# A change to a kernel

A Trainium2 kernel in raw Bass. Each change is traced through the code before it is run; then its result is given, and at the end why.

## The inputs

From the reference program:

~~~python
D_MODEL = 2048
BATCH = 1
SEQ = 512
DEPTH = 1
GRID_W = 64
CTX_LEN = 256
EPS = 1e-6
N_MOD = 6
M_HEADS = 4
M_HEAD_DIM = 256
M_WIDTH = M_HEADS * M_HEAD_DIM
M_CHUNK = 64
M_GATES = 4 * M_HEADS
M_COLS = 4 * M_WIDTH + M_GATES
CV_WIDTH = D_MODEL - M_WIDTH
CV_KSIZE = 31
CV_COLS = 2 * CV_WIDTH
D_MIX = M_WIDTH + CV_WIDTH
N_COLS = M_COLS + CV_COLS
PEER_HEADS = 8
PEER_NKEYS = 128
PEER_EXPERTS = PEER_NKEYS * PEER_NKEYS
PEER_QDIM = 256
PEER_HALF = PEER_QDIM // 2
PEER_TOPK = 16
PEER_BLOCK = 128
kernel_name = 'hybrid_mlstm_conformer_peer_dit'
_drawn_inputs = setup_inputs
def setup_inputs(seed: int = 0) -> dict:
    key = jax.random.key(seed)
    ks = jax.random.split(key, 24)
    D = D_MODEL
    def nrm(k, shape, s):
        return jax.random.normal(k, shape, jnp.float32) * s
    gate_base = jnp.concatenate([jnp.zeros((M_HEADS,), jnp.float32), jnp.linspace(3.0, 6.0, M_HEADS, dtype=jnp.float32),
                                 jnp.zeros((M_HEADS,), jnp.float32), jnp.linspace(3.0, 6.0, M_HEADS, dtype=jnp.float32)])
    return {
        'x': nrm(ks[0], (BATCH, SEQ, D), 1.0),
        'c': nrm(ks[1], (BATCH, D), 1.0),
        'ctx': nrm(ks[2], (BATCH, CTX_LEN, D), 1.0),
        'c_ctx': nrm(ks[3], (D,), 1.0),
        'w_mod': nrm(ks[4], (DEPTH, D, N_MOD * D), 0.5 * D ** -0.5),
        'b_mod': nrm(ks[5], (DEPTH, N_MOD * D), 0.02),
        'g_mix': 1.0 + nrm(ks[6], (DEPTH, D), 0.02),
        'g_ffn': 1.0 + nrm(ks[7], (DEPTH, D), 0.02),
        'w_in': nrm(ks[8], (DEPTH, D, N_COLS), D ** -0.5),
        'b_gate': gate_base + nrm(ks[9], (DEPTH, M_GATES), 0.1),
        'g_mhn': 1.0 + nrm(ks[10], (DEPTH, M_WIDTH), 0.02),
        'conv_w': nrm(ks[11], (DEPTH, CV_KSIZE, CV_WIDTH), CV_KSIZE ** -0.5),
        'conv_b': nrm(ks[12], (DEPTH, CV_WIDTH), 0.02),
        'cn_g': 1.0 + nrm(ks[13], (DEPTH, CV_WIDTH), 0.02),
        'cn_b': nrm(ks[14], (DEPTH, CV_WIDTH), 0.02),
        'w_out': nrm(ks[15], (DEPTH, D_MIX, D), D_MIX ** -0.5),
        'w_query': nrm(ks[16], (DEPTH, D, PEER_HEADS * PEER_QDIM), D ** -0.5),
        'sub_keys': nrm(ks[17], (DEPTH, 2, PEER_NKEYS, PEER_HALF), PEER_HALF ** -0.5),
        'u_emb': nrm(ks[18], (DEPTH, PEER_EXPERTS, D), D ** -0.5),
        'v_emb': nrm(ks[19], (DEPTH, PEER_EXPERTS, D), 1.0),
        'g_final': 1.0 + nrm(ks[20], (D,), 0.02),
    }
def setup_inputs(seed=0):
    import zlib
    import numpy as np
    out = dict(_drawn_inputs(seed))
    spreads = {}
    factors = {'g_mix': 3.34,
     'g_mhn': 67.899,
     'conv_b': 4.159,
     'cn_g': 56.284,
     'cn_b': 60.404,
     'g_final': 23.435,
     'g_ffn': 11.752}
    for name, (base, spread) in spreads.items():
        noise = np.random.default_rng([zlib.crc32(name.encode()), seed]).standard_normal(out[name].shape)
        drawn = base * np.exp(spread * noise) if base else spread * noise
        out[name] = __import__('jax').numpy.asarray(drawn.astype(out[name].dtype))
    for name, factor in factors.items():
        out[name] = (out[name] * factor).astype(out[name].dtype)
    return out
~~~

## The kernel

This version passes the check below. Parts that the changes do not touch are left out, as marked.

~~~python
import concourse.bass as bass
from concourse import mybir
from contextlib import ExitStack
F32 = mybir.dt.float32
F32R = mybir.dt.float32r
BF16 = mybir.dt.bfloat16
U32 = mybir.dt.uint32
ALU = mybir.AluOpType
ACT = mybir.ActivationFunctionType
AX = mybir.AxisListType
P = 128
D = 2048
KT = D // P
T = 512
C = 256
L = T + C
LT, CT = T // P, C // P
NB = 512
QT = KT // 4
GRID_W, ROWS = 64, T // 64
EPS = 1e-6
# ... lines 22 to 26 left out
CW = D - MW
CTILES = CW // P
TAPS = 31
PADW = GRID_W + TAPS - 1
PH, NK, TOPK = 8, 128, 16
# ... lines 32 to 37 left out
JD = LT - 1
TD = JD * P
CHUNKS = TD // CHUNK
GROUP = 4
GROUPS = NK // GROUP
# ... lines 43 to 45 left out
PAIRED, KV_R, WO_R = 8, 32, 48
# ... lines 47 to 56 left out
def hybrid_layer(nc, x, c, ctx_in, c_ctx, w_mod, b_mod, g_mix, g_ffn, w_in, b_gate, g_mhn, conv_w, conv_b,
# ... lines 58 to 60 left out
    q_dram = nc.dram_tensor("q", [P, 8, T], F32)
    o_dram = nc.dram_tensor("sigmoid_o", [P, 8, T], F32)
    k_dram = nc.dram_tensor("k", [P, 8, L], F32)
# ... lines 64 to 67 left out
    with ExitStack() as ctx:
        def sem(name):
            return ctx.enter_context(nc.semaphore(name))
# ... lines 71 to 73 left out
        mean_w = region("mean_w", P)[:, :]
# ... lines 75 to 77 left out
        eps_col = region("eps_col", 1)[:, :]
# ... lines 79 to 85 left out
        with ExitStack() as mixer:
            low = region("low", 28696, mixer)
            top = region("top", 12312, mixer)
# ... lines 89 to 119 left out
        with ExitStack() as gather:
# ... lines 121 to 126 left out
            rows_c = region("rows_c", D, gather)[:, :]
        with ExitStack() as sweep:
            acc = region("acc", JD * D, sweep)[:, :].rearrange("p (j n) -> p j n", j=JD)
# ... lines 130 to 135 left out
            g_final_row = region("g_final_row", D, sweep)[:, :]
# ... lines 137 to 149 left out
        xT = low[:, 12288:24576].rearrange("p (k t) -> p k t", t=L)
        UPW = ROWS * PADW
        u_pad = top[:, 0:4 * UPW].rearrange("p (c r w) -> p c r w", r=ROWS, w=PADW)
# ... lines 153 to 159 stand in the diff
        glu = top[:, 8216:12312].rearrange("p (h c t) -> p h c t", h=2, t=T)
        ln_sq = top[:, 8216:12312].rearrange("p (f t) -> p f t", t=T)
        grow = [top[0:64, 8216 + i * L:8216 + (i + 1) * L] for i in range(5)] + [top[0:64, 3072:3840]]
        gates_in = grow[4][0:GATES, :]
        g_nat, e_nat = grow[3], grow[0][:, 0:T]
        scoreT = low[:, 0:3072].rearrange("p (s t) -> p s t", t=T)
        diag_arg = low[:, 3072:4096].rearrange("p (d s t) -> p d s t", d=2, t=P)
        qT = low[:, 4096:8192].rearrange("p (f t) -> p f t", t=T)
# ... lines 168 to 178 left out
        row_acc = [row_place, row_buf_b[:, 0, :], row_buf_b[:, 1, :], col_place[:, 0:NB]]
# ... lines 180 to 194 left out
        ga2_part = [small[:, i * NB:(i + 1) * NB] for i in range(3)] + [ga2_last]
# ... lines 196 to 199 left out
        pos_b = tiny[:, 576:672].bitcast(U32).rearrange("p (i h k) -> p i h k", i=JD, k=TOPK)
        match_b = [tiny[:, 672 + i * NB:672 + (i + 1) * NB].rearrange("p (h a c) -> p h a c", h=2, c=TOPK)
# ... lines 202 to 205 left out
        neuron_out = tiny[:, 1952:1952 + 2 * TD].rearrange("p (s t) -> p s t", s=2)
        def pair_sums(j, b):
            return B1[:, j * D + b * 4 * NK:j * D + (b + 1) * 4 * NK].rearrange("p (h a c) -> p h a c", h=2, c=TOPK)
# ... lines 209 to 215 stand in the diff
        ssq2, rms2, rstd2 = stat[:, 66:70], stat[:, 70:74], stat[:, 74:78]
        ssq3, rms3, rstd3 = stat[:, 78:82], stat[:, 82:86], stat[:, 86:90]
        consts_made = sem("consts_made")
# ... lines 219 to 234 left out
        wsplit_made = sem("wsplit_made")
        gate_split_made = sem("gate_split_made")
        kv_free = sem("kv_free")
        spill_stored = sem("spill_stored")
        ln_squared = sem("ln_squared")
        ln_std_made = sem("ln_std_made")
        gate_nat = sem("gate_nat")
        gate_clear = sem("gate_clear")
        gate_spread = sem("gate_spread")
        gate_turned = sem("gate_turned")
# ... lines 245 to 250 stand in the diff
        conv_hi = sem("conv_hi")
        conv_lo = sem("conv_lo")
        ht_hi = sem("ht_hi")
# ... lines 254 to 262 left out
        set_free = sem("set_free")
# ... lines 264 to 266 left out
        conv_step = sem("conv_step")
        pass_full = sem("pass_full")
# ... lines 269 to 289 left out
        mrow_stored = [sem(f"mrow_stored{b}") for b in range(2)]
# ... lines 291 to 338 left out
        a_split_made = sem("a_split_made")
        sum_free = sem("sum_free")
        sum_full = sem("sum_full")
# ... lines 342 to 348 stand in the diff
        y_step = sem("y_step")
        y_squared = sem("y_squared")
        y_rms = sem("y_rms")
        y_made = sem("y_made")
        out_stored = sem("out_stored")
        def weight_slot(r):
            return (w_hi if r < WO_R else wo_hi)[:, r % 2, :]
        def split_hi(act, r):
# ... lines 357 to 360 left out
            nc.scalar.activation(weight_slot(r).bitcast(F32R), ring[:, at, :, :].rearrange("p k n -> p (k n)"),
                                 ACT.Copy).then_inc(whi_made, 1)
        def split_lo(pool, r):
            at = ring_place(r)[0]
            pool.wait_ge(whi_made, r + 1)
            nc.gpsimd.tensor_tensor(ring_lo[:, at, :].bitcast(F32R), ring[:, at, :, :].rearrange("p k n -> p (k n)"),
                                    weight_slot(r), op=ALU.subtract).then_inc(wsplit_made, 1)
        block = ctx.enter_context(nc.Block())
        @block.sync
        def _(sp):
            def rows(w, q):
# ... lines 372 to 374 left out
            def load(at, src):
                sp.dma_start(ring[:, at, :, :], src).then_inc(quarter_full[at], 16)
# ... lines 377 to 388 left out
            with sp.Fori(1, 8) as b:
                for q in range(4):
                    sp.wait_ge(quarter_used, b * 4 + (q - 3))
                    sp.dma_start(ring[:, q, :, :], cols(w_mod, q, b * NB)).then_inc(quarter_full[q], 16)
# ... lines 393 to 396 left out
            def row_halves(r):
                b, q = r // 4, r % 4
                for h in range(2):
                    if r == 0:
                        sp.wait_ge(quarter_used, 32)
                    else:
                        sp.wait_ge(row_added, 4 * (r - 1) + 2 * (h + 1))
# ... lines 404 to 449 left out
            for r in range(U0):
# ... lines 451 to 454 left out
                else:
                    sp.wait_ge(split_made, 2 * (r - 3))
                    sp.dma_start(ring[:, q, :, :], cols(w_query, q, b * NB)).then_inc(quarter_full[q], 16)
# ... lines 458 to 485 left out
            for b in range(2):
                sp.wait_ge(neuron_stored[b], 16 * (NK // 2 - 8))
# ... lines 488 to 491 left out
            for b in range(2):
                sp.wait_ge(neuron_stored[b], 16 * (NK // 2))
# ... lines 494 to 498 left out
            with sp.Fori(1, GROUPS // 2 - 1) as i:
                sweep_loads(i)
            sweep_loads(GROUPS // 2 - 1, last=True)
            sp.wait_ge(a_split_made, GROUPS)
            sp.dma_start(x2_sparse[:, 0:1536], x2_dram[TD:T, 0:1536]).then_inc(x2s_loaded, 16)
            sp.dma_start(weigh[:, 1, 1, 0:512], x2_dram[TD:T, 1536:D]).then_inc(x2s_loaded, 16)
# ... lines 505 to 513 stand in the diff
            nc.gpsimd.memset(mask, 0.0).then_inc(consts_made, 1)
            nc.gpsimd.memset(mean_w, 1.0 / CW).then_inc(consts_made, 1)
            nc.gpsimd.memset(eps_col, EPS)
            nc.gpsimd.memset(one_col, 1.0)
# ... lines 518 to 528 left out
            nc.gpsimd.memset(top[:, 0:4 * UPW], 0.0).then_inc(upad_clear, 1)
            for kk in range(QT):
# ... lines 531 to 535 left out
                nc.gpsimd.tensor_tensor(ring_lo[:, 0, at].bitcast(F32R), ring[:, 0, kk, :], weight_slot(0)[:, at],
                                        op=ALU.subtract).then_inc(first_split if kk < QT - 1 else wsplit_made, 1)
            def glu_product(half, c, dst):
                nc.gpsimd.tensor_tensor(out=dst, in0=glu[:, 0, c, :].rearrange("p (r w) -> p r w", w=GRID_W),
                                        in1=glu[:, 1, c, :].rearrange("p (r w) -> p r w", w=GRID_W),
                                        op=ALU.mult).then_inc(glu_used, 1)
            for r in range(1, WO_R):
                split_lo(pool, r)
                if r == 9:
                    pool.wait_ge(set_free, 4)
                    pool.wait_ge(upad_clear, 1)
                    for c in range(4):
                        glu_product(0, c, u_pad[:, c, :, TAPS // 2:TAPS // 2 + GRID_W])
                        if c % 2:
                            pool.wait_ge(glu_used, c + 1)
                            pool.sem_inc(glu_done, 1)
                if r == 17:
                    pool.wait_ge(set_free, 6)
                    pool.wait_ge(conv_step, 2 * TAPS)
                    for c in range(4):
                        glu_product(1, c, u_pad[:, c, :, TAPS // 2:TAPS // 2 + GRID_W] if c < 2 else
                                    convT[:, 4 + c, :].rearrange("p (r w) -> p r w", w=GRID_W))
                    pool.wait_ge(glu_used, 6)
                    pool.sem_inc(glu_done, 1)
                if r == 24:
                    pool.wait_ge(conv_step, 4 * TAPS)
                    pool.wait_ge(glu_used, 8)
                    for c in (2, 3):
                        last = nc.gpsimd.tensor_copy(u_pad[:, c, :, TAPS // 2:TAPS // 2 + GRID_W],
                                                     convT[:, 4 + c, :].rearrange("p (r w) -> p r w", w=GRID_W))
                        last.then_inc(glu_used, 1)
                    pool.wait_ge(glu_used, 10)
                    pool.sem_inc(glu_done, 1)
            for h in range(HEADS):
                pool.wait_ge(s_copied, 6 * (h + 1))
                for s in range(6):
                    hi = T if s >= LT else (s + 1) * P
                    pool.wait_ge(w_made, 12 * h + 6 + s + 1)
                    nc.gpsimd.tensor_tensor(probT[:, 1, s, 0:hi], probT[:, 1, s, 0:hi], scoreT[:, s, 0:hi],
                                            op=ALU.mult).then_inc(p_back_made, 1)
# ... lines 576 to 584 left out
            pool.wait_ge(mrow_stored[0], 16 * 5)
            pool.wait_ge(mrow_stored[1], 16 * 5)
# ... lines 587 to 606 left out
            for i in range(LT):
                pool.wait_ge(h2_step, i + 1)
                nc.gpsimd.tensor_tensor(h2_tile[i % 2], h2_tile[i % 2], sh2_row, op=ALU.add).then_inc(h2_made, 1)
# ... lines 610 to 636 left out
        def _(act):
            act.dma_start(vec_rows[0:16, :], c[0, :].rearrange("(k p) -> k p", p=P)).then_inc(rows_loaded, 16)
            act.dma_start(vec_rows[16:32, :], c_ctx[:].rearrange("(k p) -> k p", p=P)).then_inc(rows_loaded, 16)
            for n, src in enumerate((cn_g, cn_b, conv_b, g_mhn)):
                act.dma_start(chan_rows[8 * n:8 * n + 8, :],
                              src[0, :].rearrange("(k p) -> k p", p=P)).then_inc(rows_loaded, 16)
# ... lines 643 to 645 left out
            act.dma_start(bias_rows, b_mod[0, 2 * D:].rearrange("(r n) -> r n", n=P)).then_inc(rows_loaded, 16)
            act.dma_start(keysT, keys_t[:, :, :]).then_inc(rows_loaded, 16)
            act.dma_start(mix_rows[0:32, :], b_mod[0, 0:2 * D].rearrange("(r n) -> r n", n=P)).then_inc(rows_loaded, 16)
            act.dma_start(mix_rows[32:48, :], g_mix[0, :].rearrange("(r n) -> r n", n=P)).then_inc(rows_loaded, 16)
            def load_x(i):
                src = x[0, i * P:(i + 1) * P, :] if i < LT else ctx_in[0, (i - LT) * P:(i - LT + 1) * P, :]
                act.dma_start(x_slot[i], src).then_inc(x_loaded[i], 16)
            for i in range(6):
                load_x(i)
            act.sem_inc(set_free, 2)
# ... lines 656 to 683 left out
            for k in range(KT):
                act.wait_ge(modulated1, 2 * (k + 1))
                nc.scalar.activation(hT_hi[:, k, :].bitcast(F32R), xT[:, k, :], ACT.Copy).then_inc(h_hi, 1)
                if k == 0:
                    act.wait_ge(quarter_full[0], 16 * (ring_place(0)[1] + 1))
                    for kk in range(QT):
                        at = slice(kk * NB, (kk + 1) * NB)
                        nc.scalar.activation(weight_slot(0)[:, at].bitcast(F32R), ring[:, 0, kk, :], ACT.Copy)\
# ... lines 692 to 697 stand in the diff
                act.wait_ge(mrow_made, g + 1)
                act.dma_start(part_dram[0, 4 * g * NB:4 * (g + 1) * NB].rearrange("(b n) -> b n", b=4),
                              row_place[0:P:32, :]).then_inc(mrow_stored[g], 16)
            def copy_row(b, n, buf):
                act.wait_ge(quarter_used, rows_used_up(b, 3))
                if b >= 10:
                    act.wait_ge(mrow_stored[b % 2], 16 * (b // 2 - 3))
                nc.scalar.activation(buf[:, b % 2, :], bank[:, n, :], ACT.Copy).then_inc(mrow_made, 1)
                act.wait_ge(mrow_made, 2 + b - 7)
                act.dma_start(part_dram[:, b * NB:(b + 1) * NB], buf[0:P:32, b % 2, :])\
                   .then_inc(mrow_stored[b % 2], 16)
            def spilled(e):
                if e:
                    act.wait_ge(spill_stored, 16 * e)
            def empty_set(j):
                s = 4 * (j % 2)
                src = bank[:, s:s + 4, :]
                if j < 4:
                    if j == 2:
                        act.wait_ge(glu_used, 4)
                    nc.scalar.activation(glu[:, j % 2, :, :], src, ACT.Sigmoid if j % 2 else ACT.Copy)\
                        .then_inc(set_free, 1)
# ... lines 720 to 724 left out
                if j < 6:
                    nc.scalar.activation(buf, src, ACT.Copy, scale=HD ** -0.5).then_inc(set_free, 1)
                else:
                    nc.scalar.activation(buf, src, ACT.Sigmoid).then_inc(set_free, 1)
                act.wait_ge(set_free, 2 + j + 1)
                dst = q_dram if j < 6 else o_dram
                act.dma_start(dst[:, 4 * (j % 2):4 * (j % 2) + 4, :], buf).then_inc(spill_stored, 16)
            for j in range(PAIRED):
                for q in range(4):
# ... lines 734 to 759 stand in the diff
            def gate_steps(step):
                if step == 0:
                    act.wait_ge(pass_full, 3)
                    act.wait_ge(gate_b_loaded, 16)
                    act.wait_ge(ln_scaled, 8)
                    nc.scalar.activation(gates_in[:, C:L], bank[0:GATES, 6, :], ACT.Identity, bias=gate_b)\
                        .then_inc(gate_nat, 1)
                    nc.scalar.activation(gates_in[:, 0:C], bank[0:GATES, 7, 0:C], ACT.Identity, bias=gate_b)\
# ... lines 768 to 774 left out
                elif step == 1:
                    act.wait_ge(gate_spread, 64)
                    for kind in range(2):
                        for d in range(2):
                            r = slice(32 * d, 32 * d + 32)
                            for at in (slice(0, C), slice(C, L)):
                                dst = grow[kind][r, at]
# ... lines 782 to 786 left out
                    nc.scalar.activation(grow[3], grow[2], ACT.Exp, scale=-1.0).then_inc(gate_act, 1)
                    act.wait_ge(gate_act, 2)
                    nc.scalar.activation(grow[4], grow[3], ACT.Ln, bias=one_col[0:64, :]).then_inc(gate_act, 1)
                elif step == 2:
                    act.wait_ge(gate_dve, 5)
                    nc.scalar.activation(grow[1], grow[2], ACT.Exp, scale=-1.0).then_inc(gate_act, 1)
            for n in range(4):
                for q in range(4):
                    r = KV_R + 4 * n + q
                    act.wait_ge(quarter_used, weights_used(r))
                    if q == 3:
                        empty_kv(n)
                    if r + 2 < WO_R:
# ... lines 800 to 812 stand in the diff
                                                 bias=chan_col[:, 8 + f:9 + f], scale=chan_col[:, f:f + 1])\
                                .then_inc(conv_done, 1)
                    if n == 3 and q < 3:
                        gate_steps(q)
            act.wait_ge(pass_full, 4)
            nc.scalar.activation(g_col, bank[:, 6, 0:384].rearrange("p (s r) -> p s r", r=64), ACT.Copy)\
                .then_inc(set_free, 1)
            nc.scalar.activation(e_col, bank[:, 7, 0:256].rearrange("p (s r) -> p s r", r=64), ACT.Copy)\
                .then_inc(set_free, 1)
            for h in range(HEADS):
                for s in range(6):
# ... lines 824 to 827 left out
                    nc.scalar.activation(scoreT[:, s, :], bank[:, s % 2, :], ACT.Copy).then_inc(s_copied, 1)
                for d in range(2):
# ... lines 830 to 833 left out
                    for s in range(6):
                        g = g_col[:, s, r:r + 1]
                        if s >= LT:
                            last = nc.scalar.activation(probT[:, d, s, :], bank[:, 2 + d, :], ACT.Exp, bias=g,
                                                        scale=-1.0)
                        else:
                            lo, hi = ((s + 1) * P, T) if d == 0 else (0, s * P)
                            if hi > lo:
                                nc.scalar.activation(probT[:, d, s, lo:hi], bank[:, 2 + d, lo:hi], ACT.Exp, bias=g,
                                                     scale=-1.0)
# ... lines 844 to 856 left out
            nc.scalar.activation(hrms, hssq, ACT.Sqrt, bias=eps_col, scale=1.0 / HD).then_inc(h_rms, 1)
            for f in range(8):
                act.wait_ge(ht_mixed, f + 1)
                nc.scalar.activation(mix_hi[:, f, :].bitcast(F32R), oT[:, f, :], ACT.Copy).then_inc(ht_hi, 1)
            def squares(b):
                for j in range(LT):
# ... lines 863 to 866 left out
                    nc.scalar.activation(square2_out, x2[:, j, b * NB:(b + 1) * NB], ACT.Square,
                                         accum_out=hssq[:, 4 * j + b:4 * j + b + 1]).then_inc(x2_squared, 1)
# ... lines 869 to 876 left out
            nc.scalar.activation(rms2, ssq2, ACT.Sqrt, bias=eps_col, scale=1.0 / D).then_inc(x2_rms, 1)
# ... lines 878 to 993 left out
            for k in range(8):
# ... lines 995 to 997 left out
                if k == 0:
                    store_neurons(NK - 1, 1)
                    for j in range(JD):
                        act.dma_start(x2_dense[:, j, :], x2_dram[j * P:(j + 1) * P, :]).then_inc(last_rows, 16)
# ... lines 1002 to 1004 left out
                if k == 6:
                    act.wait_ge(act_made, 1)
                    for b in range(2):
                        act.wait_ge(neuron_stored[b], 16 * (NK // 2))
                    act.dma_start(g_final_row, g_final[:].partition_broadcast(P)).then_inc(last_rows, 16)
                    for i in range(LT):
                        act.dma_start(ga2_part[i], mod_dram[3 * D + i * NB:3 * D + (i + 1) * NB].partition_broadcast(P))\
                           .then_inc(last_rows, 16)
# ... lines 1013 to 1017 left out
            for k in range(6):
                sweep_unit(NK - 8 + k, k % 4)
                if k == 1:
                    a_hi(1, GROUPS - 1)
            act.wait_ge(s_step, 2)
            nc.scalar.activation(square_s[:, 0:D], y_sparse, ACT.Square, accum_out=hssq[:, 12:13])\
                .then_inc(s_squared, 1)
            act.wait_ge(s_squared, 1)
            nc.scalar.activation(rms3[:, 3:4], hssq[:, 12:13], ACT.Sqrt, bias=eps_col, scale=1.0 / D)\
# ... lines 1027 to 1041 stand in the diff
            dve.wait_ge(setup_cols, 2)
            nc.vector.tensor_copy(chan_col, bank[:, 2, 0:32])
            nc.vector.tensor_copy(mix_col, bank[:, 3, 0:48])
            nc.vector.tensor_copy(conv_col, bank[:, 1, 0:CTILES * TAPS]).then_inc(dve_a, 1)
            dve.wait_ge(csig_made, 1)
            nc.vector.tensor_tensor(c_silu, bank[:, 0, 0:32], c_sig, ALU.mult).then_inc(dve_a, 1)
# ... lines 1048 to 1059 left out
            def normalise(i):
                dve.wait_ge(x_rms, i + 1)
                nc.vector.reciprocal(rstd[:, i:i + 1], rms[:, i:i + 1]).then_inc(dve_a, 1)
                dve.wait_ge(dve_a, 3 + i)
                nc.vector.tensor_scalar(x_slot[i], x_slot[i], rstd[:, i:i + 1], None, ALU.mult).then_inc(h_made, 1)
# ... lines 1065 to 1075 left out
            nc.vector.scalar_tensor_tensor(mod_col[:, KT:2 * KT, :], mod_col[:, KT:2 * KT, :], 1.0,
                                           mix_col[:, 32:48].unsqueeze(2).to_broadcast([P, KT, 2]), ALU.add,
                                           ALU.mult).then_inc(dve_a, 1)
# ... lines 1079 to 1084 left out
            for k in range(KT):
                for v, at in enumerate((slice(0, T), slice(T, L))):
                    nc.vector.tensor_scalar(xT[:, k, at], xT[:, k, at], mod_col[:, KT + k, v:v + 1],
                                            mod_col[:, k, v:v + 1], ALU.mult, ALU.add).then_inc(modulated1, 1)
                if k:
                    rest1(k - 1)
# ... lines 1091 to 1100 stand in the diff
                    factor = c_silu[:, q * QT + kk:q * QT + kk + 1]
                    if q == 0 and kk == 0:
                        nc.vector.tensor_scalar(rows, ring[:, 3, kk, :], factor, None, ALU.mult).then_inc(row_added, 1)
                        continue
                    dve.wait_ge(row_added, 4 * r + kk)
# ... lines 1106 to 1118 stand in the diff
                dve.wait_ge(glu_done, pair + 1)
                for tap in range(TAPS):
                    for cc in range(2):
                        n = 2 * TAPS * pair + 2 * tap + cc
                        f = 2 * pair + cc
                        conv_turn(n)
                        y = convT[:, f, :].rearrange("p (r w) -> p r w", w=GRID_W)
                        u = u_pad[:, f % 4, :, tap:tap + GRID_W]
                        w = conv_col[:, f * TAPS + tap:f * TAPS + tap + 1]
                        if tap == 0:
                            nc.vector.tensor_scalar(y, u, w, chan_col[:, 16 + f:17 + f], ALU.mult, ALU.add)\
                                .then_inc(conv_step, 1)
                        else:
                            dve.wait_ge(conv_step, n - 1)
                            nc.vector.scalar_tensor_tensor(y, u, w, y, ALU.mult, ALU.add).then_inc(conv_step, 1)
            dve.wait_ge(pass_full, 1)
# ... lines 1135 to 1138 left out
            nc.vector.reciprocal(ln_inv, ln_std).then_inc(ln_rstd, 1)
# ... lines 1140 to 1149 left out
            nc.vector.tensor_tensor_scan(grow[3], one_col[0:64, :].to_broadcast([64, L]), grow[5], 0.0, ALU.mult,
                                         ALU.add).then_inc(gate_dve, 1)
# ... lines 1152 to 1156 left out
            nc.vector.tensor_tensor(grow[2], grow[3], grow[5], ALU.add).then_inc(gate_dve, 1)
            dve.wait_ge(gate_act, 4)
            for d in range(2):
# ... lines 1160 to 1162 left out
                if d == 0:
                    dve.wait_ge(mrow_stored[0], 16)
                    dve.wait_ge(mrow_stored[1], 16)
# ... lines 1166 to 1170 left out
                nc.vector.tensor_copy(e_x, grow[1][r, C:L]).then_inc(gate_dve, 1)
# ... lines 1172 to 1303 left out
            def dot(n):
# ... lines 1305 to 1308 left out
                rows = gathered_rows[n % 3].rearrange("p (b n) -> p b n", b=4)
# ... lines 1310 to 1399 left out
            nc.vector.tensor_tensor(gate_g, gate_g, soft[:, 32:64].unsqueeze(2).to_broadcast([P, LT * PH, TOPK]),
                                    ALU.mult).then_inc(slots_made, 1)
# ... lines 1402 to 1429 left out
            def weigh_group(g):
# ... lines 1431 to 1433 left out
                nc.vector.tensor_tensor(neurons, neurons, gates, ALU.mult).then_inc(weighed, 1)
# ... lines 1435 to 1439 left out
            def full_bank(unit, j):
                if j < JD - 1:
                    dve.wait_ge(sum_full, 2 * unit + j + 1)
                else:
                    dve.wait_ge(split_used, 2 * (V0 + unit) + 2)
                return bank[:, 4 + (JD * unit + j) % 4, :]
            def flush(unit, j):
                src = full_bank(unit, j)
                part = acc[:, j, (unit % 4) * NB:(unit % 4 + 1) * NB]
                if unit < 4:
                    nc.vector.tensor_copy(part, src).then_inc(sum_free, 1)
# ... lines 1451 to 1472 stand in the diff
                rows = gathered_rows[n % 3].rearrange("p (b n) -> p b n", b=4)
                if m == 0:
                    nc.vector.tensor_scalar(sparse_bank, rows, act_s[:, 0:1], None, ALU.mult).then_inc(rows_used, 1)
                    return
                dve.wait_ge(rows_used, n)
                nc.vector.scalar_tensor_tensor(sparse_bank, rows, act_s[:, m:m + 1], sparse_bank, ALU.mult, ALU.add)\
                    .then_inc(rows_used, 1)
            weigh_group(0)
            dot(NK - 5)
            dot(NK - 4)
            rest_group(0)
            rows_added = 0
# ... lines 1485 to 1490 stand in the diff
                if unit < 3:
                    dot(NK - 3 + unit)
                if unit == 3:
# ... lines 1494 to 1508 stand in the diff
                if unit == NK - 4:
                    dve.wait_ge(rows_used, 2 * SLOTS)
                    for q in range(4):
                        last = nc.vector.tensor_tensor(y_sparse[:, q * NB:(q + 1) * NB], bank[:, q, :],
                                                       ga2_part[q], ALU.mult)
                    last.then_inc(s_step, 1)
                if unit == NK - 3:
                    dve.wait_ge(s_step, 1)
                    dve.wait_ge(x2s_loaded, 32)
# ... lines 1518 to 1542 stand in the diff
            pe.wait_ge(consts_made, 5)
            pe.wait_ge(rows_loaded, 16 * 12)
            nc.tensor.transpose(bank[:, 0, 0:32], vec_rows, ident[0:32, 0:32]).then_inc(setup_cols, 1)
            nc.tensor.transpose(bank[:, 2, 0:32], chan_rows, ident[0:32, 0:32])
            nc.tensor.transpose(bank[:, 3, 0:48], mix_rows, ident[0:48, 0:48])
            for f in range(CTILES):
                last = nc.tensor.transpose(bank[:, 1, TAPS * f:TAPS * (f + 1)], conv_rows[:, f * P:(f + 1) * P],
                                           ident[0:TAPS, 0:TAPS])
# ... lines 1551 to 1585 left out
            def row_unit(b, q, n):
                pe.wait_ge(quarter_full[q], 16 * (MOD2 + b - PAIRED + 1))
                row_quarter(n, q, q)
            def weight_parts(r, kk, at):
                cols = slice(kk * NB + at.start, kk * NB + at.stop)
                return [weight_slot(r)[:, cols], ring_lo[:, ring_place(r)[0], cols]]
# ... lines 1592 to 1598 stand in the diff
                last.then_inc(row_meaned, 1)
            for j in range(PAIRED):
                par = j % 2
                pe.wait_ge(set_free, j + 1)
                for q in range(4):
                    r = 4 * j + q
                    if r:
                        pe.wait_ge(wsplit_made, r + 1)
                    for kk in range(QT):
                        k = q * QT + kk
                        if r == 0:
                            if kk < QT - 1:
                                pe.wait_ge(first_split, kk + 1)
                            else:
                                pe.wait_ge(wsplit_made, 1)
                        if j == 0:
                            pe.wait_ge(h_split, k + 1)
# ... lines 1616 to 1621 stand in the diff
                    if r == 16:
                        pe.wait_ge(set_free, j + 2)
                        mean_rows(0)
            def kv_block(n):
                for q in range(4):
                    r = KV_R + 4 * n + q
                    pe.wait_ge(wsplit_made, r + 1)
                    for kk in range(QT):
                        k = q * QT + kk
                        seen = []
                        def first_use(b):
                            if k or b in seen:
                                return
                            seen.append(b)
                            if n:
# ... lines 1637 to 1642 stand in the diff
                                first_use(m)
                                mm3(bank[:, m, :], w, h_parts(k, slice(0, T)), k == 0, k == KT - 1)
                                b = 4 + m // 2
                                first_use(b)
                                last = mm3(bank[:, b, (m % 2) * C:(m % 2 + 1) * C], w, h_parts(k, slice(T, L)),
                                           k == 0 and m % 2 == 0, k == KT - 1 and m % 2 == 1)
                        else:
                            for b in BANK_ORDER:
                                first_use(b)
                                last = mm3(bank[:, b, :], h_parts(k, slice(b * P, (b + 1) * P)),
                                           weight_parts(r, kk, slice(0, NB)), k == 0, k == KT - 1)
# ... lines 1654 to 1670 stand in the diff
            for k in range(KT):
                w = [gate_split[:, h, k * GATES:(k + 1) * GATES] for h in range(2)]
                mm3(bank[0:GATES, 6, :], w, h_parts(k, slice(0, T)), k == 0, k == KT - 1)
                last = mm3(bank[0:GATES, 7, 0:C], w, h_parts(k, slice(T, L)), k == 0, k == KT - 1)
            last.then_inc(pass_full, 1)
            kv_block(3)
# ... lines 1677 to 1683 left out
            last.then_inc(pass_full, 1)
            pe.wait_ge(kv_free, 24)
            pe.wait_ge(set_free, 2 + PAIRED + 2)
# ... lines 1687 to 1892 left out
~~~

## The check

Each version is built for the chip and then run in the instruction-level simulator with its race detector on. The run must end, and the outputs must be finite and agree with the reference within bounds. A version can fail by a data race, a semaphore race, a deadlock, NaN or inf, wrong values, a read of memory that it has not written, or a refusal by the build. The simulator fills memory that was never written with NaN and refuses most reads of bytes that still belong to an earlier tile. The race detector takes semaphore waits and drains, with what follows from them, as order. Queue order serves between TensorE's matmuls and transposes, except in the row-tile case below; on another engine it does not order a compute instruction's write after an earlier compute instruction's read, whatever the distance. It also counts as data races, when nothing orders them, two engines on one PSUM bank and 32-partition quadrant, reads included; two matmuls from different row tiles of one tiling mode into one bank and quadrant; and two Pool instructions in which different Q7 cores both read or both write the same 16 partitions, the cores being counted from each operand's start partition. A wait on an engine's compute instruction covers its earlier compute instructions. Most reads of SBUF or PSUM bytes last written under another tensor's name are refused, padding included.

## Change 1, to the kernel above

~~~diff
--- before.py
+++ after.py
@@ -153,7 +153,7 @@
         row_buf_b = top[:, 3072:4096].rearrange("p (b n) -> p b n", b=2)
         spill = top[:, 0:3072]
         spill_q = top[:, 8216:10264].rearrange("p (m t) -> p m t", t=T)
-        spill_k = spill.rearrange("p (m t) -> p m t", t=L)
+        spill_k = [top[:, 8216:11288].rearrange("p (m t) -> p m t", t=L), spill.rearrange("p (m t) -> p m t", t=L)]
         spill_v = spill.rearrange("p (s n) -> p s n", n=NB)
         ln_std, ln_inv = top[:, 3072:3584], top[:, 3584:4096]
         convT = top[:, 4120:8216].rearrange("p (f t) -> p f t", t=T)
@@ -209,7 +209,6 @@
         stage = B1[:, 0:8192].rearrange("p (i t) -> p i t", t=CHUNK)
         x2_sparse, y_sparse = weigh[:, 1, 0, :], rows_b
         square_s = weigh[:, 0, :, :].rearrange("p w n -> p (w n)")
-        gated = rows_c[:, 0:JD * NB].rearrange("p (j n) -> p j n", j=JD)
         bank = ctx.enter_context(nc.psum_tensor("bank", [P, 8, 512], F32))
         ssq, rms, rstd = stat[:, 0:6], stat[:, 6:12], stat[:, 12:18]
         hssq, hrms, hrstd = stat[:, 18:34], stat[:, 34:50], stat[:, 50:66]
@@ -245,6 +244,7 @@
         qk_loaded = [sem(f"qk_loaded{h}") for h in range(HEADS)]
         row_full = [sem(f"row_full{h}") for h in range(2)]
         row_added = sem("row_added")
+        row_taken = sem("row_taken")
         row_meaned = sem("row_meaned")
         v_loaded = [sem(f"v_loaded{h}") for h in range(HEADS)]
         o_loaded = sem("o_loaded")
@@ -342,7 +342,6 @@
         last_rows = sem("last_rows")
         x2s_loaded = sem("x2s_loaded")
         merge_step = sem("merge_step")
-        merged = sem("merged")
         s_step = sem("s_step")
         s_squared = sem("s_squared")
         s_rms = sem("s_rms")
@@ -505,9 +504,11 @@
             sp.wait_ge(y_made, 1)
             sp.dma_start(out[0, TD:T, :], y_sparse).then_inc(out_stored, 16)
             for j in range(JD):
-                sp.wait_ge(y_made, j + 2)
-                sp.dma_start(out[0, j * P:(j + 1) * P, :], acc[:, j, :]).then_inc(out_stored, 16)
-            sp.wait_ge(out_stored, 16 * LT)
+                for h in range(2):
+                    at = slice(h * 1024, (h + 1) * 1024)
+                    sp.wait_ge(y_made, 2 * j + h + 2)
+                    sp.dma_start(out[0, j * P:(j + 1) * P, at], acc[:, j, at]).then_inc(out_stored, 16)
+            sp.wait_ge(out_stored, 16 * (1 + 2 * JD))
         @block.gpsimd
         def _(pool):
             nc.gpsimd.memset(ident, 0.0).then_inc(consts_made, 1)
@@ -692,6 +693,11 @@
                             .then_inc(first_hi if kk < QT - 1 else whi_made, 1)
                 if k == 3:
                     split_hi(act, 1)
+            def take_rows(b):
+                act.wait_ge(row_added, 16 * (b + 1))
+                if b >= 4:
+                    act.wait_ge(mrow_stored[0], 16)
+                nc.scalar.activation(row_acc[b % 4], bank[:, 7 - 4 * (b % 2), :], ACT.Copy).then_inc(row_taken, 1)
             def store_rows(g):
                 act.wait_ge(row_meaned, g + 1)
                 nc.scalar.activation(row_place, bank[:, 6, :], ACT.Copy, scale=float(CW)).then_inc(mrow_made, 1)
@@ -734,26 +740,28 @@
                     r = 4 * j + q
                     act.wait_ge(quarter_used, weights_used(r))
                     split_hi(act, r + 2)
-                    if r == 16:
-                        store_rows(0)
+                    if q == 2:
+                        if j == 4:
+                            store_rows(0)
+                        take_rows(j)
                     if q == 3:
                         empty_set(j)
             def empty_kv(n):
                 spilled(4 + n)
-                if n == 0:
+                if n == 1:
                     act.wait_ge(conv_step, 8 * TAPS)
                 for b in BANK_ORDER:
                     if n >= 2:
                         dst, src = spill_v[:, b, :], bank[:, b, :]
                     elif b < 4:
-                        dst, src = spill_k[:, b, 0:T], bank[:, b, :]
+                        dst, src = spill_k[n][:, b, 0:T], bank[:, b, :]
                     else:
                         m = 2 * (b - 4)
-                        dst, src = spill_k[:, m:m + 2, T:L], bank[:, b, :].rearrange("p (m t) -> p m t", m=2)
+                        dst, src = spill_k[n][:, m:m + 2, T:L], bank[:, b, :].rearrange("p (m t) -> p m t", m=2)
                     nc.scalar.activation(dst, src, ACT.Copy).then_inc(kv_free, 1)
                 act.wait_ge(kv_free, 6 * (n + 1))
                 if n < 2:
-                    act.dma_start(k_dram[:, 4 * n:4 * n + 4, :], spill_k).then_inc(spill_stored, 16)
+                    act.dma_start(k_dram[:, 4 * n:4 * n + 4, :], spill_k[n]).then_inc(spill_stored, 16)
                 else:
                     act.dma_start(v_dram[:, :, 2 * n - 4:2 * n - 2, :].rearrange("p s h e -> p s (h e)"), spill_v)\
                        .then_inc(spill_stored, 16)
@@ -800,13 +808,13 @@
                         split_hi(act, r + 2)
                     if n == 0 and q == 1:
                         store_rows(1)
-                    if n == 1 and q == 0:
+                    if n == 2 and q == 0:
                         act.wait_ge(ln_sub, 8)
                         nc.scalar.activation(ln_sq, convT, ACT.Square).then_inc(ln_squared, 1)
-                    if n == 2 and q == 0:
+                    if n == 2 and q == 2:
                         act.wait_ge(pass_full, 2)
                         nc.scalar.activation(ln_std, bank[:, 6, :], ACT.Sqrt, bias=eps_col).then_inc(ln_std_made, 1)
-                    if n == 2 and q == 2:
+                    if n == 3 and q == 0:
                         act.wait_ge(ln_scaled, 8)
                         for f in range(CTILES):
                             nc.scalar.activation(convT[:, f, :], convT[:, f, :], ACT.Silu,
@@ -1027,15 +1035,16 @@
                 .then_inc(s_rms, 1)
             for o in range(4 * JD):
                 q, j = o // JD, o % JD
-                act.wait_ge(merged, o + 1)
+                act.wait_ge(merge_step, 2 * (o + 1))
                 if o:
                     act.wait_ge(y_squared, o)
                 nc.scalar.activation(square_s[:, D:D + NB], acc[:, j, q * NB:(q + 1) * NB], ACT.Square,
                                      accum_out=hssq[:, 4 * j + q:4 * j + q + 1]).then_inc(y_squared, 1)
-            for j in range(JD):
-                act.wait_ge(y_step, 2 * j + 1)
-                nc.scalar.activation(rms3[:, j:j + 1], ssq3[:, j:j + 1], ACT.Sqrt, bias=eps_col, scale=1.0 / D)\
-                    .then_inc(y_rms, 1)
+                if q == 3:
+                    act.wait_ge(y_step, 2)
+                    act.wait_ge(y_squared, o + 1)
+                    nc.scalar.activation(rms3[:, j:j + 1], hssq[:, 4 * j + 3:4 * j + 4], ACT.Sqrt,
+                                         bias=ssq3[:, j:j + 1], scale=1.0 / D).then_inc(y_rms, 1)
         @block.vector
         def _(dve):
             dve.sem_inc(mod_bank_free, 2)
@@ -1091,10 +1100,9 @@
             rest1(KT - 1)
             def sum_rows(r):
                 b, q = r // 4, r % 4
-                rows = row_acc[b % 4]
-                if b == 4 and q == 0:
-                    dve.wait_ge(row_meaned, 1)
-                    dve.wait_ge(mrow_stored[0], 16)
+                rows = bank[:, 7 - 4 * (b % 2), :]
+                if q == 0:
+                    dve.wait_ge(set_free, b + 2)
                 for kk in range(QT):
                     if kk % 2 == 0:
                         dve.wait_ge(row_full[kk // 2], 16 * (r + 1))
@@ -1106,13 +1114,13 @@
                     nc.vector.scalar_tensor_tensor(rows, ring[:, 3, kk, :], factor, rows, ALU.mult, ALU.add)\
                         .then_inc(row_added, 1)
             def conv_turn(n):
-                if n < 176 and n % 8 == 0:
-                    sum_rows(8 + n // 8)
-                    dve.wait_ge(wsplit_made, 10 + n // 8)
-                if n >= 176 and (n - 176) % 14 == 0:
-                    if n < 176 + 28:
-                        sum_rows(30 + (n - 176) // 14)
-                    dve.wait_ge(wsplit_made, 32 + (n - 176) // 14)
+                if n < 132 and n % 6 == 0:
+                    sum_rows(8 + n // 6)
+                    dve.wait_ge(wsplit_made, 10 + n // 6)
+                if n >= 132 and (n - 132) % 14 == 0:
+                    if n < 132 + 28:
+                        sum_rows(30 + (n - 132) // 14)
+                    dve.wait_ge(wsplit_made, 32 + (n - 132) // 14)
             for r in range(8):
                 sum_rows(r)
             for pair in range(CTILES // 2):
@@ -1451,22 +1459,24 @@
                     return
                 dve.wait_ge(sum_free, JD * (unit - 4) + j + 1)
                 nc.vector.tensor_tensor(part, part, src, ALU.add).then_inc(sum_free, 1)
-            def merge_ahead(unit, j):
+            def merge(unit, j):
                 q = unit % 4
+                o = JD * q + j
                 part = acc[:, j, q * NB:(q + 1) * NB]
+                flush(unit, j)
                 dve.wait_ge(sum_free, JD * unit + j + 1)
                 nc.vector.tensor_tensor(part, part, ga2_part[q], ALU.mult).then_inc(merge_step, 1)
-                dve.wait_ge(merge_step, 2 * (JD * q + j) + 1)
+                dve.wait_ge(merge_step, 2 * o + 1)
                 nc.vector.tensor_tensor(part, part, x2_dense[:, j, q * NB:(q + 1) * NB], ALU.add)\
                     .then_inc(merge_step, 1)
-            def merge(unit, j):
-                q = unit % 4
-                part = acc[:, j, q * NB:(q + 1) * NB]
-                src = full_bank(unit, j)
-                nc.vector.tensor_tensor(gated[:, j, :], src, ga2_part[q], ALU.mult).then_inc(sum_free, 1)
-                dve.wait_ge(sum_free, JD * unit + j + 1)
-                dve.wait_ge(merge_step, 2 * (JD * q + j) + 2)
-                nc.vector.tensor_tensor(part, part, gated[:, j, :], ALU.add).then_inc(merged, 1)
+            def finish(j):
+                dve.wait_ge(y_rms, j + 1)
+                nc.vector.reciprocal(rstd3[:, j:j + 1], rms3[:, j:j + 1]).then_inc(y_step, 1)
+                dve.wait_ge(y_step, 3 + j)
+                for h in range(2):
+                    at = slice(h * 1024, (h + 1) * 1024)
+                    nc.vector.scalar_tensor_tensor(acc[:, j, at], acc[:, j, at], rstd3[:, j:j + 1], g_final_row[:, at],
+                                                   ALU.mult, ALU.mult).then_inc(y_made, 1)
             def add_rows(m):
                 n = SLOTS + m
                 dve.wait_ge(gathered[n % 3], 16 * (n // 3 + 1))
@@ -1485,6 +1495,8 @@
             for unit in range(NK):
                 g = unit // 4
                 flush_here = merge if g == GROUPS - 1 else flush
+                if unit == NK - 4:
+                    dve.wait_ge(last_rows, 16 * (JD + 1 + LT))
                 flush_here(unit, 0)
                 if unit % 4 == 0 and g + 1 < GROUPS:
                     weigh_group(g + 1)
@@ -1494,15 +1506,9 @@
                     dve.wait_ge(nval_gelu, 1)
                     nc.vector.tensor_tensor(act_s, nval, gate_s, ALU.mult).then_inc(act_made, 1)
                     dve.wait_ge(act_made, 1)
-                if g == GROUPS - 2:
-                    if unit % 4 == 0:
-                        dve.wait_ge(last_rows, 16 * (JD + 1 + LT))
-                    merge_ahead(unit, 0)
                 flush_here(unit, 1)
                 if unit % 4 == 2 and g + 1 < GROUPS:
                     rest_group(g + 1)
-                if g == GROUPS - 2:
-                    merge_ahead(unit, 1)
                 while rows_added < SLOTS and 3 + rows_added - rows_added // 16 <= unit:
                     add_rows(rows_added)
                     rows_added += 1
@@ -1518,25 +1524,24 @@
                     nc.vector.tensor_tensor(y_sparse[:, 0:1536], y_sparse[:, 0:1536], x2_sparse, ALU.add)
                     nc.vector.tensor_tensor(y_sparse[:, 1536:D], y_sparse[:, 1536:D], weigh[:, 1, 1, 0:512], ALU.add)\
                         .then_inc(s_step, 1)
-                if unit == NK - 1:
+                if unit == NK - 2:
                     dve.wait_ge(s_rms, 1)
                     nc.vector.reciprocal(rstd3[:, 3:4], rms3[:, 3:4]).then_inc(s_step, 1)
                     dve.wait_ge(s_step, 3)
-                    dve.wait_ge(last_rows, 16 * (JD + 1 + LT))
+                if unit == NK - 1:
+                    finish(0)
+                flush_here(unit, 2)
+                if unit == NK - 2:
                     nc.vector.scalar_tensor_tensor(y_sparse, y_sparse, rstd3[:, 3:4], g_final_row, ALU.mult, ALU.mult)\
                         .then_inc(y_made, 1)
-                flush_here(unit, 2)
-                if g == GROUPS - 2:
-                    merge_ahead(unit, 2)
-            for j in range(JD):
-                dve.wait_ge(y_squared, 3 * JD + j + 1)
-                nc.vector.tensor_reduce(ssq3[:, j:j + 1], hssq[:, 4 * j:4 * j + 4], AX.X, ALU.add)\
-                    .then_inc(y_step, 1)
-                dve.wait_ge(y_rms, j + 1)
-                nc.vector.reciprocal(rstd3[:, j:j + 1], rms3[:, j:j + 1]).then_inc(y_step, 1)
-                dve.wait_ge(y_step, 2 * j + 2)
-                nc.vector.scalar_tensor_tensor(acc[:, j, :], acc[:, j, :], rstd3[:, j:j + 1], g_final_row, ALU.mult,
-                                               ALU.mult).then_inc(y_made, 1)
+                    dve.wait_ge(y_squared, 3 * JD)
+                    nc.vector.tensor_reduce(ssq3[:, 0:JD], hssq[:, 0:4 * JD].rearrange("p (j q) -> p j q", q=4)[:, :, 0:3],
+                                            AX.X, ALU.add).then_inc(y_step, 1)
+                    dve.wait_ge(y_step, 1)
+                    nc.vector.tensor_scalar(ssq3[:, 0:JD], ssq3[:, 0:JD], 1.0 / D, EPS, ALU.mult, ALU.add)\
+                        .then_inc(y_step, 1)
+            finish(1)
+            finish(2)
         @block.tensor
         def _(pe):
             mm = nc.tensor.matmul
@@ -1592,7 +1597,7 @@
             def h_parts(k, at):
                 return [hT_hi[:, k, at], hT_lo[:, k, at]]
             def mean_rows(g):
-                pe.wait_ge(row_added, 64 * (g + 1))
+                pe.wait_ge(row_taken, 4 * (g + 1))
                 for b in range(4):
                     last = mm(bank[32 * b:32 * b + 32, 6, :], mean_w[:, 0:32], row_acc[b], start=True, stop=True,
                               tile_position=(0, 32 * b))
@@ -1616,6 +1621,8 @@
                         for m in range(4):
                             if k == 0 and j == 5 and m == 2:
                                 pe.wait_ge(mrow_made, 1)
+                            if k == 0 and j and m == 3:
+                                pe.wait_ge(row_taken, j)
                             last = mm3(bank[:, 4 * par + m, :], weight_parts(r, kk, slice(m * P, (m + 1) * P)),
                                        h_parts(k, slice(0, T)), k == 0, k == KT - 1)
                     last.then_inc(quarter_used, 1)
@@ -1637,6 +1644,8 @@
                                 pe.wait_ge(kv_free, 6 * (n - 1) + BANK_ORDER.index(b) + 1)
                             elif b >= 4:
                                 pe.wait_ge(set_free, 2 + PAIRED)
+                            elif b == 3:
+                                pe.wait_ge(row_taken, PAIRED)
                         if n < 2:
                             for m in range(4):
                                 w = weight_parts(r, kk, slice(m * P, (m + 1) * P))
@@ -1654,17 +1663,17 @@
                     last.then_inc(quarter_used, 1)
                     if r == KV_R:
                         mean_rows(1)
+                    if r == KV_R + 9:
+                        norm_pass(ln_squared, 1, ln_sq)
+            def norm_pass(made, count, src):
+                pe.wait_ge(made, count)
+                for f in range(CTILES):
+                    last = mm(bank[:, 6, :], mean_w, src[:, f, :], start=f == 0, stop=f == CTILES - 1)
+                last.then_inc(pass_full, 1)
             kv_block(0)
-            pe.wait_ge(conv_step, 8 * TAPS)
+            kv_block(1)
             pe.wait_ge(mrow_made, 2)
-            for f in range(CTILES):
-                last = mm(bank[:, 6, :], mean_w, convT[:, f, :], start=f == 0, stop=f == CTILES - 1)
-            last.then_inc(pass_full, 1)
-            kv_block(1)
-            pe.wait_ge(ln_squared, 1)
-            for f in range(CTILES):
-                last = mm(bank[:, 6, :], mean_w, ln_sq[:, f, :], start=f == 0, stop=f == CTILES - 1)
-            last.then_inc(pass_full, 1)
+            norm_pass(conv_step, 8 * TAPS, convT)
             kv_block(2)
             pe.wait_ge(gate_split_made, 2)
             pe.wait_ge(ln_std_made, 1)
~~~

### Trace

1. Hunks in order.
- `spill_k` becomes two places: `top[8216:11288]` and `top[0:3072]`.
- `gated` goes; `row_taken` is new; `merged` goes.
- SP stores the output of each j in two halves, waiting `y_made` at 2j+h+2.
- ACT gains `take_rows(b)`, from bank 7 or 3 into `row_acc[b % 4]`; it runs at q == 2 of each pass, with `store_rows(0)` just before it at j == 4.
- `empty_kv` waits for the convolution at n == 1 instead of n == 0; the layer norm's ACT steps move later.
- ACT's final square roots take `ssq3` as bias.
- DVE's `sum_rows` accumulates in PSUM. `conv_turn` changes its period from 8 to 6 and its threshold from 176 to 132.
- DVE's merge and finish are rewritten.
- PE waits on `row_taken`; its norm passes move.

2. Bank ownership for the row sums. `rows = bank[:, 7 - 4 * (b % 2), :]` gives b=0 bank 7, b=1 bank 3, b=7 bank 3. Can PE meet DVE there?
- Pass j=0 uses banks 0-3 and j=1 uses 4-7.
- At k == 0, m == 3, PE waits `row_taken, j`. So j=1 touches bank 7 after b=0 is taken, and j=2 touches bank 3 after b=1 is taken.
- In the other direction, `dve.wait_ge(set_free, b + 2)` gives 3 for b=1, which is `empty_set(0)` on top of the initial 2. For b=7 it gives 9, which is `empty_set(6)`.
- The K/V block's bank 3 waits `row_taken, PAIRED` = 8.
Each handover has a wait on both sides. DVE reads one PSUM tensor and writes fp32, which is legal. The earlier users of bank 7 are in lines left out.

3. Counts of `take_rows`. Each `sum_rows` adds 4, so b complete is 16(b+1), as waited. `mean_rows(0)` waits 4 and `mean_rows(1)` waits 8. For b=4 ACT rewrites `row_place` after `mrow_stored[0]` reaches 16; `store_rows(0)` was issued just before on ACT, behind `row_meaned` 1, so PE has read the old rows. That agrees.

4. Can ACT block for ever in `take_rows(3)` at r=14? It needs `row_added` 64, which is `sum_rows(15)`. With the new period that sits at n=42 (8 + 42//6 = 15). Before it, DVE at n=36 waits `wsplit_made` 16, meaning splits 0 to 15. `split_hi(15)` was issued at r=13, and Pool has no long wait between r=9 and r=17. So this one moves on.

5. Next, the same schedule against Pool's own waits. Pool's loop is `for r in range(1, WO_R): split_lo(pool, r)`, and after `split_lo(17)` come `pool.wait_ge(set_free, 6)` and `pool.wait_ge(conv_step, 2 * TAPS)`, i.e. 62. `wsplit_made` gets 1 from the first quarter (its earlier pieces go to `first_split`) and 1 from each `split_lo`. When Pool stands at that wait the value is 18. PE's `wsplit_made, r + 1` confirms that count for r=17.

6. DVE by hand, pair 0, with `conv_turn(n)` ahead of conv instruction n:
- n=0: `sum_rows(8)`, wait `wsplit_made` 10.
- n=6: `sum_rows(9)`, wait 11.
- n=24: `sum_rows(12)`, wait 14.
- n=42: `sum_rows(15)`, wait 17.
- n=48: `sum_rows(16)`, wait 18. Pool reaches that with `split_lo(17)`.
- n=54: `sum_rows(17)`, then `dve.wait_ge(wsplit_made, 10 + 9)` = 19.

The value 19 needs `split_lo(18)`, which stands after Pool's wait for `conv_step` 62. At that point DVE has issued conv instructions 0 to 53 only, so `conv_step` can be at most 54. The remaining eight come after DVE's wait. Does anything else raise either semaphore? The exact pairing `conv_step, n - 1` in the tap loop and PE's r + 1 leave no room for extra increments. The two queues wait on each other.

7. The old schedule against the same pair, as a control on the arithmetic. With period 8, n=48 waits 16, n=56 waits 17, and n=64 waits 18. All conv instructions through n=61 were thus issued with `wsplit_made` at 17 or less, so `conv_step` 62 was reachable. The old code resolves; the new period is what crosses Pool's block.

8. Could the r == 17 block be avoided by timing? Both waits are unconditional in each engine's queue, and nothing before them depends on a race. ACT reaches `empty_set(3)` at r=15, so Pool's `set_free` 6 is met. It is `conv_step` that never arrives. PE needs `wsplit_made` 19 at r=18 and stops too.

9. K spill places. `spill_k[0]` overlaps `glu`, `spill_q` and `ln_sq`. `spilled(4)` covers the four Q/O stores. `ln_sq` is written at n == 2, q == 0, after `empty_kv(1)` waited `spilled(5)` = 80, which includes K block 0's store. `spill_k[1]` overlaps `u_pad` (4·752 = 3008 columns), and the n == 1 wait for `conv_step` 248 protects it. These would hold if reached.

10. The norm passes. `norm_pass(conv_step, ...)` runs before `kv_block(2)`, and the squares pass comes at r = KV_R + 9, i.e. n=2, q=1. ACT squares at n=2, q=0 and waits `pass_full` 2 at q=2. No circle there.

11. The tail.
- `y_step` gets 2 from the reduce and scale, then `finish(j)` waits 3+j.
- ACT uses `bias=ssq3` holding the sum of three quarters/D + EPS, and scale 1/D on the fourth: algebraically the same mean square.
- `y_made`: sparse 1, then 2 per j, matching SP.
- At unit NK-1, `finish(0)` precedes `flush_here(unit, 2)`. It needs `y_squared` 10 and `merge_step` 20, both from unit NK-1's j=0, already issued. No fault is met there.

12. Weighing. The bank handovers, spill moves and tail counts close by printed waits. The changed period in `conv_turn` does not: DVE at n=54 holds for `wsplit_made` 19 while Pool, at 18, holds for `conv_step` 62 with at most 54 available. That stop is certain on every schedule and comes early in the run. The only rival is a race reported before it in lines left out, such as earlier users of bank 7 or `col_place`, and nothing printed supports one. The forecast is a deadlock.

Verdict before the run: it deadlocks (chance of passing: 3 in 100).

### Result

The version deadlocked.

~~~text
DeadlockException: Deadlock detected!
simulate(): machine quiescent with 44 timeline(s) still parked — deadlock:
  core 0 I-12256: parked on SemWait { wait: SyncWait { sync_type: semaphore, id: 125, ant_name: Some("wsplit_made"), wait_mode: sem_ge_imm, wait_value: Some(19), wait_reg: None }, receive_overhead_ns: 29 }
  core 0 I-1
~~~

## Trying a fix

Step 6 found this: the message's `wsplit_made` 19 is the value that DVE waits for at n=54; the rest is cut. The same slip follows: n=96 waits 26, but Pool stops at 25 for `conv_step` 124. The repair needs 62 steps within 18 and 124 within 25; period 8 supplies both.

~~~diff
--- before.py
+++ after.py
@@ -1115,11 +1115,8 @@
                         .then_inc(row_added, 1)
             def conv_turn(n):
-                if n < 132 and n % 6 == 0:
-                    sum_rows(8 + n // 6)
-                    dve.wait_ge(wsplit_made, 10 + n // 6)
-                if n >= 132 and (n - 132) % 14 == 0:
-                    if n < 132 + 28:
-                        sum_rows(30 + (n - 132) // 14)
-                    dve.wait_ge(wsplit_made, 32 + (n - 132) // 14)
+                if n % 8 == 0:
+                    if n < 192:
+                        sum_rows(8 + n // 8)
+                    dve.wait_ge(wsplit_made, 10 + n // 8)
             for r in range(8):
                 sum_rows(r)
~~~

At n=56 DVE waits 17 and at n=120 it waits 25, so both of Pool's blocks open. Rows 8 to 31 still come once each, in the same order against the splits, and the last wait, 40 at n=240, is the change's own, before `empty_kv(1)` needs 248 steps. The remaining risk is a second fault hidden so far: earlier users of bank 7 or `col_place` in left-out lines, or the rewritten tail. Chance of passing: 80 in 100.

The patched version passed the check.

The run passed, not on a chip, and confirms the pacing cure; the `n=96` stop was never reached alone and rests on arithmetic. The message's 19 need not be DVE's: PE's `pe.wait_ge(wsplit_made, r + 1)` also asks 19 at `r=18`. Given up are the change's period 6, threshold and period 14. The wait for 40 also moves: the change had it at `n=244`, the patch has it at `n=240`. Period 8 is the smallest single period that opens both blocks; past the 124th step the pacing could differ.

## Why change 1 failed

The rule comes from the code: two queues must not each hold at a wait whose increment stands behind the other's wait. One of them may, if the other's wait is met by what comes before it. Before the change, the longer period protected the same Pool lines: the first count asked beyond each block fell at n = 72 and n = 128, after the awaited steps. The hang guide in the Trainium skill names unsatisfiable semaphore waits as a cause of hangs, so a chip would likely hang too (not run).

The trace in hindsight. Steps 5 and 6 decided it, and they hold; step 7's control on the old period pointed to the repair. Step 12 closed the search without testing the `r == 24` block, which the try then recounted; the patched version relieves both blocks by one change. The rival in left-out lines, raised in steps 2 and 12, was reported by neither run. The closings of the bank handovers, spill places, norm passes and tail agree with the pass, since the patched version keeps those lines.

To carry over. When the pacing of one queue's waits on another queue's counter changes, recompute at every block where that other queue waits back: the counter's value there against the highest value asked before the awaited step. Do this for each such block, not only the first that fails.
